# A change to a kernel

A Trainium2 kernel in Tile for eight cores. Each change is traced through the code before it is run; then its result is given, and at the end why.

## The inputs

From the reference program:

~~~python
D_MODEL = 1024
BATCH = 1
SEQ = 512
DEPTH = 2
HEAD_DIM = 64
ROPE_DIMS = HEAD_DIM // 4
ROPE_THETA = 500000.0
Q_BLOCK = 128
CONV_W = 3
CONV_WIDTH = 512
DIFF_HEADS = 4
DIFF_V_DIM = 2 * HEAD_DIM
NSA_HEADS = 8
NSA_GROUPS = 2
NSA_HPG = NSA_HEADS // NSA_GROUPS
CMP_BLOCK = 32
CMP_STRIDE = 16
SEL_BLOCK = 64
SEL_TOPK = 16
N_LOCAL_SEL = 2
WINDOW = 512
PHI_HIDDEN = 128
BRANCH_WIDTH = 512
N_BRANCHES = 3
D_FF = 2816
ALPHA = (2 * DEPTH) ** 0.25
BETA = (8 * DEPTH) ** -0.25
LN_EPS = 1e-5
NEG = -1e30
BIG = 1e30
COL_SIZES = (CONV_WIDTH, CONV_WIDTH, CONV_WIDTH,
             DIFF_HEADS * 2 * HEAD_DIM, DIFF_HEADS * 2 * HEAD_DIM, DIFF_HEADS * DIFF_V_DIM,
             NSA_HEADS * HEAD_DIM, 6 * NSA_GROUPS * HEAD_DIM, N_BRANCHES * NSA_HEADS,
             N_BRANCHES * D_MODEL)
D_IN = sum(COL_SIZES)
SPLIT_POINTS = tuple(int(c) for c in np.cumsum(COL_SIZES)[:-1])
kernel_name = 'hybrid_conv_diffattn_nsa_trunk'
_drawn_inputs = setup_float32
def setup_float32(seed: int = 0) -> dict:
    key = jax.random.key(0)
    k = jax.random.split(key, 20)
    def nrm(kk, shape, scale):
        return jax.random.normal(kk, shape, jnp.float32) * scale
    return {
        'x': nrm(k[0], (BATCH, SEQ, D_MODEL), 1.0),
        'w_in': nrm(k[1], (DEPTH, D_MODEL, D_IN), D_MODEL ** -0.5),
        'conv_a_w': nrm(k[2], (DEPTH, CONV_W, CONV_WIDTH), CONV_W ** -0.5),
        'diff_lambda': nrm(k[3], (DEPTH, 4, HEAD_DIM), 0.1),
        'diff_subln': 1.0 + nrm(k[4], (DEPTH, DIFF_V_DIM), 0.02),
        'nsa_cmp_pos': nrm(k[5], (DEPTH, 2, CMP_BLOCK, HEAD_DIM), 0.1),
        'nsa_phi_w1': nrm(k[6], (DEPTH, 2, CMP_BLOCK * HEAD_DIM, PHI_HIDDEN), (CMP_BLOCK * HEAD_DIM) ** -0.5),
        'nsa_phi_w2': nrm(k[7], (DEPTH, 2, PHI_HIDDEN, HEAD_DIM), PHI_HIDDEN ** -0.5),
        'w_branch': nrm(k[8], (DEPTH, N_BRANCHES, BRANCH_WIDTH, D_MODEL), BRANCH_WIDTH ** -0.5),
        'w_o': nrm(k[9], (DEPTH, D_MODEL, D_MODEL), BETA * D_MODEL ** -0.5),
        'ln1_g': 1.0 + nrm(k[10], (DEPTH, D_MODEL), 0.02),
        'ln1_b': nrm(k[11], (DEPTH, D_MODEL), 0.02),
        'ffn_w_up': nrm(k[12], (DEPTH, D_MODEL, 2 * D_FF), D_MODEL ** -0.5),
        'ffn_conv_w': nrm(k[13], (DEPTH, CONV_W, 2 * D_FF), CONV_W ** -0.5),
        'ffn_conv_b': nrm(k[14], (DEPTH, 2 * D_FF), 0.02),
        'ffn_w_down': nrm(k[15], (DEPTH, D_FF, D_MODEL), BETA * D_FF ** -0.5),
        'ln2_g': 1.0 + nrm(k[16], (DEPTH, D_MODEL), 0.02),
        'ln2_b': nrm(k[17], (DEPTH, D_MODEL), 0.02),
    }
def setup_float32(seed=0):
    import zlib
    import numpy as np
    out = dict(_drawn_inputs(seed))
    spreads = {}
    factors = {'diff_lambda': 6.817, 'diff_subln': 8.0, 'nsa_cmp_pos': 8.0, 'ffn_conv_b': 5.922}
    for name, (base, spread) in spreads.items():
        noise = np.random.default_rng([zlib.crc32(name.encode()), seed]).standard_normal(out[name].shape)
        drawn = base * np.exp(spread * noise) if base else spread * noise
        out[name] = __import__('jax').numpy.asarray(drawn.astype(out[name].dtype))
    for name, factor in factors.items():
        out[name] = (out[name] * factor).astype(out[name].dtype)
    return out
def setup_inputs():
    return {k: jnp.asarray(v).astype(jnp.bfloat16) for k, v in setup_float32(0).items()}
~~~

## The kernel

This version passes the check below. Parts that the changes do not touch are left out, as marked.

~~~python
import math
import ml_dtypes
import numpy as np
import concourse.bass as bass
from concourse import mybir
AF = mybir.ActivationFunctionType
ALU = mybir.AluOpType
AX = mybir.AxisListType
BF = mybir.dt.bfloat16
F32 = mybir.dt.float32
S = 512
D = 1024
DEPTH = 2
DFF = 2816
FC = DFF // 8
ALPHA = (2 * DEPTH) ** 0.25
EPS = 1e-5
NEGM = -1e30
NCMP = 31
ZC = 547
ALL8 = ("core_a", "core_b", "hbm")
DBG = None
def input_shard_spec():
    return {
        "conv_a_w": (None, None, ALL8),
        "w_branch": (None, None, None, ALL8),
        "w_o": (None, None, ALL8),
        "ffn_w_down": (None, ALL8, None),
    }
# ... lines 30 to 68 left out
def kernel(tc, ins, outs):
    nc = tc.nc
    out = outs[0]
    V, A, P, T = nc.vector, nc.scalar, nc.gpsimd, nc.tensor
    pid = nc.sync.partition_id()
    pid_a = nc.scalar.partition_id()
    pid_g = nc.gpsimd.partition_id()
    pid_t = nc.tensor.partition_id()
    pid_v = nc.vector.partition_id()
    grp = pid // 4
    hd = pid // 2
    quad = pid % 4
    tb, tp, tf = _tables()
    tbd = nc.inline_tensor(tb, name="tab_bf")
    tpd = nc.inline_tensor(tp, name="tab_par")
    tfd = nc.inline_tensor(tf, name="tab_f32")
    NTB, NTP, NTF = tb.shape[1], tp.shape[2], tf.shape[1]
    def dbg(name, ap):
        if DBG is not None:
            DBG(nc, name, ap)
    from contextlib import ExitStack
    with ExitStack() as es:
# ... lines 91 to 96 left out
        def MM():
            return pmm.tile([128, 512], F32, tag="mm", name="mm")
        TT = MM
        cb = cpool.tile([128, NTB], BF, name="cb")
        xt = one.tile([128, 4, D], BF, tag="xt", name="xt")
        x = ins["x"]
        nc.scalar.dma_start(out=cb[:, 0:128], in_=tbd[:, 0:128])
        for b in range(4):
            nc.sync.dma_start(out=xt[:, b], in_=x[0, 128 * b : 128 * b + 128, :])
        cp = cpool.tile([128, NTP], BF, name="cp")
        cf = cpool.tile([128, NTF], F32, name="cf")
# ... lines 108 to 112 left out
        nhalf = cpool.tile([128, 2], F32, name="nhalf")
        V.memset(nhalf[:], -0.5)
        yR = [xpool.tile([128, 8, 384], BF, name=f"yR{h}") for h in range(2)]
        mdh = [xpool.tile([128, 4096], BF, name=f"mdh{h}") for h in range(2)]
# ... lines 117 to 119 left out
        gR = [[xpool.tile([128, 8, 256], BF, name=f"gR{n}{h}") for h in range(2)] for n in range(2)]
        sR = [[xpool.tile([128, 8, 4], F32, name=f"sR{n}{h}") for h in range(2)] for n in range(2)]
        cR = [xpool.tile([128, 8, 192], BF, name=f"cR{h}") for h in range(2)]
        shared = [t[:] for grpt in (yR, mdh, *gR, *sR, cR) for t in grpt]
        cc = es.enter_context(tc.collective(replica_groups=[list(range(8))], shared_outs=shared, sems=36))
        semi = [0]
        w_in = ins["w_in"]
        def seg(l, off, wd):
            return w_in[l][:, bass.ds(off, wd)].rearrange("(k p) c -> p k c", p=128)
        def loads(l, s, which, gated):
            def go(dst, src):
                if gated:
                    z = dst
                    while len(z.shape) > 2:
                        z = z[:, 0]
                    V.memset(z[0:1, 0:1], 0.0)
                nc.sync.dma_start(out=dst, in_=src)
            if "wt" in which:
                s.wt = wpool.tile([128, 8, ZC], BF, tag="wt", name=f"wt{l}")
# ... lines 139 to 143 left out
                for c, off, wd in [
                    *((32 * i, grp * 64 + nsa[i] * 32 + 3584, 32) for i in range(3)),
                    (96, 3072 + pid * 64, 64),
                    (160, pid % 2 * 512 + hd * 128 + 1536, 128),
                    (288, 2560 + pid * 64, 64),
                    (352, pid * 64, 64),
                    (416, 512 + pid * 64, 64),
                    (480, 1024 + pid * 64, 64),
                    (544, 4352 + pid * 3, 3),
                ]:
                    go(s.wt[:, :, c : c + wd], seg(l, off, wd))
                    yield
            if "w1" in which:
                s.w1 = wpool.tile([128, 32, 128], BF, tag="w1", name=f"w1_{l}")
                s.w2 = wpool.tile([128, 2, 64], BF, tag="w2", name=f"w2_{l}")
                for kv in range(2):
                    w1s = ins["nsa_phi_w1"][l, kv].rearrange("(j d) h -> d j h", d=64)
                    for j in range(0, 32, 16):
                        go(s.w1[64 * kv : 64 * kv + 64, j : j + 16], w1s[:, j : j + 16])
                        yield
                go(s.w2[:], ins["nsa_phi_w2"][l].rearrange("v h d -> h v d"))
                yield
            if "wg" in which:
                s.wg = wpool.tile([128, 8, 384], BF, tag="wg", name=f"wg{l}")
                for b in range(3):
                    go(s.wg[:, :, 128 * b : 128 * b + 128], seg(l, pid * 128 + (4376 + 1024 * b), 128))
                    yield
            if "br" in which:
                wac = wpool.tile([128, 8, 128], BF, tag="wac", name=f"wac{l}")
                wb = wpool.tile([128, 4, 128], BF, tag="wb", name=f"wb{l}")
                wo = wpool.tile([128, 8, 128], BF, tag="wo", name=f"wo{l}")
                s.br = wac, wb, wo
                w = ins["w_branch"]
                go(wac[0:64], w[l, 0].rearrange("(r p) c -> p r c", p=64))
# ... lines 178 to 183 left out
            if "ffn" in which:
                wu = wpool.tile([128, 8, 768], BF, tag="wu", name=f"wu{l}")
                wd_ = wpool.tile([128, 3, D], BF, tag="wd", name=f"wd{l}")
                s.ffn = wu, wd_
                up = ins["ffn_w_up"][l]
                V.memset(wu[:, :, 384 + FC : 768], 0.0)
                for k in range(0, 8, 4):
                    go(wu[:, k : k + 4, 0:384], up[512 * (k // 4) : 512 * (k // 4) + 512, bass.ds(pid * FC, 384)].rearrange("(k p) c -> p k c", p=128))
                    yield
                    go(
                        wu[:, k : k + 4, 384 : 384 + FC],
                        up[512 * (k // 4) : 512 * (k // 4) + 512, bass.ds(pid * FC + DFF, FC)].rearrange("(k p) c -> p k c", p=128),
                    )
                    yield
                dn = ins["ffn_w_down"][l]
                go(wd_[:, 0:2, :], dn[0:256].rearrange("(t p) c -> p t c", p=128))
                yield
                go(wd_[0:96, 2, :], dn[256:352])
                yield
        class St:
            pass
        L = [St() for _ in range(DEPTH)]
        for i, _ in enumerate(loads(0, L[0], ("wt", "w1", "wg", "br", "ffn"), False)):
            if i == 3:
                nc.sync.dma_start(out=cf[:], in_=tfd[:, :])
            if i == 5:
                nc.sync.dma_start(out=cb[:, 128:NTB], in_=tbd[:, 128:NTB])
                nc.sync.dma_start(out=cp[:], in_=tpd[bass.ds(pid, 1)].rearrange("a p c -> p (a c)"))
        mpar = cp[:, 0:256]
        sel = cp[:, 256:320]
        c16 = cf[:, 0:64].rearrange("p (b f) -> p b f", b=4)
        s16 = cf[:, 64:128].rearrange("p (b f) -> p b f", b=4)
        cval = cf[:, 128:132]
        flg = cpool.tile([128, 3], F32, name="flg")
        cch = cpool.tile([128, 3, 4, 16], F32, name="cch")
        sch = cpool.tile([128, 3, 4, 16], F32, name="sch")
        V.tensor_copy(flg[:], cp[:, 320:323])
        ones_f = cf[:, 132:260]
        c6, s6 = (cf[:, 260 + 192 * i : 452 + 192 * i].rearrange("p (h u d) -> p h u d", h=2, u=6) for i in range(2))
        lnp = [ins["ln1_g"], ins["ln1_b"], ins["ln2_g"], ins["ln2_b"]]
        r1 = one.tile([1, 2 * 192], BF, name="r1")
        P.dma_start(out=r1[:], in_=ins["conv_a_w"].rearrange("l j c -> (l j c)").rearrange("(a f) -> a f", a=1))
        posr = one.tile([32, 2, 2, 64], BF, name="posr")
        P.dma_start(out=posr[:], in_=ins["nsa_cmp_pos"].rearrange("l v j d -> j l v d"))
        lr = one.tile([1, 2, 4, 64], BF, name="lr")
        P.dma_start(out=lr[:], in_=ins["diff_lambda"].rearrange("(a l) v d -> a l v d", a=1))
        rows = one.tile([128, 128], BF, name="rows")
        V.memset(rows[:], 0.0)
        P.dma_start(out=rows[72:74, :], in_=ins["diff_subln"][:, :])
        for i, v in enumerate(lnp):
            P.dma_start(out=rows[16 * i : 16 * i + 16, :], in_=v.rearrange("l (k c) -> (l k) c", c=128))
            P.dma_start(out=rows[64 + 2 * i : 66 + 2 * i, :], in_=v[:, bass.ds(pid_g * 128, 128)])
        rows2 = one.tile([8, 2, FC], BF, name="rows2")
        P.dma_start(
            out=rows2[0:6],
            in_=ins["ffn_conv_w"].rearrange("l j (a c) -> (l j) a c", a=2)[:, :, bass.ds(pid_g * FC, FC)],
        )
        P.dma_start(
            out=rows2[6:8], in_=ins["ffn_conv_b"].rearrange("l (a c) -> l a c", a=2)[:, :, bass.ds(pid_g * FC, FC)]
        )
        xo = one.tile([128, 4, 128], BF, name="xo")
        P.dma_start(
            out=xo[:], in_=x[0][:, bass.ds(pid_g * 128, 128)].rearrange("(b p) c -> p b c", p=128)
        )
        gbo = [cpool.tile([2, 2, 128], BF, name=f"gbo{n}") for n in range(2)]
        for n in range(2):
            for g in range(2):
                P.dma_start(
                    out=gbo[n][g : g + 1],
                    in_=lnp[2 * n + g][:, bass.ds(pid_g * 128, 128)].rearrange("(a l) c -> a l c", a=1),
                )
        gbf = cpool.tile([2, D], BF, name="gbf")
# ... lines 256 to 259 left out
        for k in range(8):
            pt = MM()
            for b in range(4):
                T.matmul(pt[:, 128 * b : 128 * b + 128], xt[:, b, 128 * k : 128 * k + 128], ident, start=True, stop=True)
            V.tensor_copy(gR[1][0][:, k, :], pt[:, 0:256])
            V.tensor_copy(gR[1][1][:, k, :], pt[:, 256:512])
        prm = cpool.tile([128, 128], F32, name="prm")
        fpr = cpool.tile([128, 6, 8], F32, name="fpr")
        gbT = cpool.tile([128, 2, 2, 8, 2], BF, name="gbT")
        caw = cpool.tile([128, 2, 3, 64], BF, name="caw")
        nlam = cpool.tile([128, 2], F32, name="nlam")
        slg = cpool.tile([128, 2], F32, name="slg")
        posT = cpool.tile([128, 2, 32], BF, name="posT")
        diag = [cpool.tile([128, 6, 3, 128], BF, name=f"dg{l}") for l in range(2)]
        def own(ln, gb, l):
            i = 64 + 2 * (2 * ln + gb) + l
            return prm[:, i : i + 1]
        gh = cpool.tile([128, 2], F32, name="gh")
        def fconv(l, au, j, t):
            i = 3 * l + j if j < 3 else 6 + l
            return fpr[:, 3 * au + t, i : i + 1]
        nl = one.tile([1, 2], F32, name="nl")
        def params0():
            lp = one.tile([1, 2, 2, 64], F32, name="lp")
            lr4 = lr[:].rearrange("a l (v w) d -> a l v w d", w=2)
            V.tensor_tensor(lp[:], lr4[:, :, :, 0, :], lr4[:, :, :, 1, :], ALU.mult)
            ls = one.tile([1, 2, 2], F32, name="ls")
            V.tensor_reduce(ls[:], lp[:], AX.X, ALU.add)
            A.activation(ls[:], ls[:], AF.Exp)
            V.tensor_tensor(nl[:], ls[:, :, 1], ls[:, :, 0], ALU.subtract)
            for l in range(2):
                li = 0.8 - 0.6 * math.exp(-0.3 * l)
                V.tensor_scalar(nl[:, l : l + 1], nl[:, l : l + 1], -li, None, ALU.add)
        def params1():
            pt = TT()
            T.matmul(pt[:, 0:384], ones_b[0:1, :], r1[:], start=True, stop=True)
            T.matmul(pt[:, 384:386], ones_f[0:1, :], nl[:], start=True, stop=True)
            for l in range(2):
                T.matmul(pt[:, 400 + 32 * l : 432 + 32 * l], posr[:, l].rearrange("j v d -> j (v d)"), ident[0:32, 0:32], start=True, stop=True)
            V.tensor_copy(caw[:], pt[:, 0:384].rearrange("p (l j c) -> p l j c", l=2, j=3))
            V.tensor_copy(nlam[:], pt[:, 384:386])
            V.tensor_copy(posT[:], pt[:, 400:464].rearrange("p (l j) -> p l j", l=2))
        def params2():
# ... lines 303 to 318 left out
                        gbT[:, ln, :, :, g], prm[:, 32 * ln + 16 * g : 32 * ln + 16 * g + 16].rearrange("p (l k) -> p l k", l=2),
                        2.0 * g - 1.0, None, ALU.mult,
                    )
            for l in range(2):
                li = 0.8 - 0.6 * math.exp(-0.3 * l)
                V.tensor_scalar(slg[:, l : l + 1], prm[:, 72 + l : 73 + l], 1.0 - li, None, ALU.mult)
        def make_diag(l):
            for t in range(6):
                for j in range(3):
                    if j == 1:
                        V.tensor_scalar(diag[l][:, t, j, :], ident, fconv(l, t // 3, j, t % 3), None, ALU.mult)
                    else:
                        A.activation(diag[l][:, t, j, :], ident, AF.Copy, scale=fconv(l, t // 3, j, t % 3))
                yield
        pfq = [iter(())]
        def bcast(dst, src, pfn=3, a2a=False):
            sem = cc.sems[semi[0]]
            semi[0] += 1
            if a2a:
                cc.remote_dma_broadcast_einops(dst, src, remote_sem=sem, rearrange="R p S f -> S p R f")
            else:
                cc.remote_dma_broadcast_einops(dst, src, remote_sem=sem, repeat="R p f -> S p R f")
            cc.wait_inc(sem, 16, acquire=[dst])
            for _ in range(pfn):
                next(pfq[0], None)
        class Norm:
            def __init__(self, l, n, h, col=True):
                self.col = col
                st = work.tile([128, 2, 2], F32, tag="st", name="st")
                V.tensor_reduce(st[:].rearrange("p b s -> p (b s)"), sR[n][h][:].rearrange("p r s -> p s r"), AX.X, ALU.add)
                m2 = work.tile([128, 2], F32, tag="m2", name="m2")
                V.tensor_tensor(m2[:], st[:, :, 0], st[:, :, 0], ALU.mult)
                ve = work.tile([128, 2], F32, tag="ve", name="ve")
                V.scalar_tensor_tensor(ve[:], st[:, :, 1], EPS, m2[:], ALU.add, ALU.subtract)
                self.rstd = work.tile([128, 2], F32, tag="rstd", name="rstd", bufs=4)
                P.tensor_tensor(self.rstd[:], ve[:], nhalf[:, 0:2], ALU.pow)
                self.nsb = work.tile([128, 2, 3], BF, tag="nsb", name="nsb", bufs=4)
# ... lines 356 to 358 left out
            def fin(self):
# ... lines 360 to 369 left out
                self.rows = work.tile([2, 256], BF, tag="lnr", name="lnr", bufs=4)
                V.tensor_copy(self.rows[:], pt[0:2, 256:512])
                if self.col:
                    self.bc = work.tile([128, 256], F32, tag="lbc", name="lbc", bufs=4)
                    A.copy(self.bc[:], pt[:, 0:256])
        def gw(dst, w, ln, l, ncol):
# ... lines 376 to 378 left out
            gc = one.tile([128, 9, 2], BF, tag="gc", name="gc")
# ... lines 380 to 385 left out
                n = ncol - 128 * nf
                V.tensor_copy(gc[0:n, nf], pt[0:n, 2 * nf : 2 * nf + 2])
            yield
            for c0 in range(0, nt, 4):
                pt = MM()
                c1 = min(c0 + 4, nt)
                for c in range(c0, c1):
                    n = min(128, ncol - 128 * c)
                    T.matmul(pt[0:2, 128 * (c - c0) : 128 * (c - c0) + n], gc[0:n, c, :], ident[0:n, 0:n], start=True, stop=True)
                m = min(ncol, 128 * c1) - 128 * c0
                V.tensor_copy(dst[:, 128 * c0 : 128 * c0 + m], pt[0:2, 0:m])
            yield
        def resid_send(l, n, h, ps, scale):
            rg = work.tile([128, 256], BF, tag="rg", name="rg", bufs=4)
            A.activation(rg[:], ps, AF.Copy, scale=own(n, 0, l) if n else gh[:, l : l + 1])
            bcast(gR[n][h][:], rg[:])
            r = work.tile([128, 256], BF, tag="r", name="r")
            A.activation(r[:], ps, AF.Copy, scale=scale)
            sq = work.tile([128, 256], BF, tag="sq", name="sq")
            A.activation(sq[:], ps, AF.Square, scale=scale)
            def send():
                pt = TT()
                for b in range(2):
                    T.matmul(pt[:, 2 * b : 2 * b + 1], r[:, 128 * b : 128 * b + 128], ones_b[:, 0:1], start=True, stop=True)
                    T.matmul(pt[:, 2 * b + 1 : 2 * b + 2], sq[:, 128 * b : 128 * b + 128], ones_b[:, 0:1], start=True, stop=True)
                ss = work.tile([128, 4], F32, tag="ss4", name="ss4", bufs=4)
                V.tensor_scalar(ss[:], pt[:, 0:4], 1.0 / D, None, ALU.mult)
                bcast(sR[n][h][:], ss[:], 0)
            return rg, send
        evi = [0]
        def evac(dst, src, sc=None):
            evi[0] += 1
            if evi[0] % 2:
                if sc is None:
                    V.tensor_copy(dst, src)
                else:
                    V.tensor_scalar(dst, src, sc, None, ALU.mult)
            else:
                A.activation(dst, src, AF.Copy, scale=1.0 if sc is None else sc)
        def layer_tiles(l):
            s = L[l]
            s.vsw = one.tile([128, 4, 2, 65], BF, tag="vsw", name="vsw")
            s.vd = one.tile([128, 4, 129], BF, tag="vd", name="vd")
            s.zc = one.tile([128, 4, 195], BF, tag="zc", name="zc")
            P.memset(s.vsw[:, :, :, 64:65], 1.0)
            P.memset(s.vd[:, :, 128:129], 1.0)
            s.kdT = one.tile([128, 512], BF, tag="kdT", name="kdT")
            s.qdT = one.tile([128, 256], BF, tag="qdT", name="qdT")
            s.kswT = one.tile([128, 512], BF, tag="kswT", name="kswT")
            s.nqT = one.tile([128, 512], BF, tag="nqT", name="nqT")
            s.kcvT = one.tile([128, 512], BF, tag="kcvT", name="kcvT")
            s.yt = one.tile([128, 4, 128], BF, tag="yt", name="yt")
            s.up = one.tile([128, 4, 3, 64], BF, tag="up", name="up")
            s.ng = one.tile([128, 4, 3], F32, tag="ng", name="ng")
            s.tg = one.tile([128, 3, 512], BF, tag="tg", name="tg")
            s.oc = one.tile([128, 4, 64], F32, tag="oc", name="oc")
            s.hb = one.tile([128, 2], F32, tag="hb", name="hb")
            s.hg = one.tile([128, 2, NCMP], BF, tag="hg", name="hg")
            s.kcc = one.tile([64, NCMP], BF, tag="kcc", name="kcc")
            s.xa = work.tile([128, 512], BF, tag="xa", name="xa")
            s.nin = [None, None]
            s.zs = [None, None]
            s.nmid = [None, None]
            s.rg1 = [None, None]
            s.rg2 = [None, None]
        def ffn_tiles(l):
            s = L[l]
            s.hbuf = one.tile([128, 6, 514], BF, tag="xt", name="hbuf")
            P.memset(s.hbuf[:, :, 0:2], 0.0)
            s.xb = work.tile([128, 512], BF, tag="xa", name="xb")
            s.gbu = one.tile([2, 768], BF, tag="gbu", name="gbu")
            return gw(s.gbu, s.ffn[0], 0, l, 768)
        def fold_in(l):
            s = L[l]
            s.gbz = one.tile([2, ZC], BF, name="gbz")
            s.gbg = one.tile([2, 384], BF, name="gbg")
            yield from gw(s.gbz, s.wt, 1, l - 1, ZC)
            yield from gw(s.gbg, s.wg, 1, l - 1, 384)
        def ropes():
            for i in range(3):
                V.tensor_scalar(cch[:, i], c16, -1.0, flg[:, i : i + 1], ALU.add, ALU.mult)
                V.tensor_scalar(sch[:, i], s16, flg[:, i : i + 1], None, ALU.mult)
            V.tensor_scalar(cch[:], cch[:], 1.0, None, ALU.add)
        def Z(l, h):
            s = L[l]
            xh = gR[1][h]
            zc = s.zc
            zs = work.tile([128, 960], BF, tag="zs", name="zs")
            s.zs[h] = zs
            zch = zs[:, 0:192].rearrange("p (u d b) -> p u b d", u=3, b=2)
            znv = zs[:, 192:704]
            def mm(pt, b, k0=0, k1=8):
                for k in range(k0, k1):
                    T.matmul(pt[:, 0:352], xh[:, k, 128 * b : 128 * b + 128], s.wt[:, k, 0:352], start=(k == 0), stop=(k == 7 and l == 0))
            def mc(pt, b, k0=0, k1=8):
                for k in range(k0, k1):
                    T.matmul(
                        pt[:, 256 * b : 256 * b + 195], xh[:, k, 128 * b : 128 * b + 128], s.wt[:, k, 352:547],
                        start=(k == 0 and b == 0), stop=(k == 7 and l == 0), skip_group_check=True,
                    )
            def ln(o, b, c0, c1):
                if l > 0:
                    T.matmul(o, s.nin[h].rows[:, 128 * b : 128 * b + 128], s.gbz[:, c0:c1], start=False, stop=True, skip_group_check=c0 > 0)
                    return s.nin[h].rstd[:, b : b + 1]
                return None
            def close(pt, b):
                sc = ln(pt[:, 0:352], b, 0, 352)
                evac(zch[:, :, b, :], pt[:, 0:96].rearrange("p (u d) -> p u d", u=3), sc)
                evac(zs[:, 320 + 128 * b : 448 + 128 * b], pt[:, 160:288], sc)
                n2 = zs[:, 192 + 64 * b : 256 + 64 * b], zs[:, 576 + 64 * b : 640 + 64 * b]
                evac(n2[0], pt[:, 96:160], sc)
                evac(n2[1], pt[:, 288:352], sc)
            def rope(z, c, sn, n):
                ta = work.tile([128, 6, 16], F32, tag="ropa", name="ropa", bufs=1).rearrange(n, b=2)
                tb2 = work.tile([128, 6, 16], F32, tag="ropb", name="ropb", bufs=1).rearrange(n, b=2)
                V.tensor_tensor(ta, z[..., 0:16], c, ALU.mult)
                V.tensor_tensor(tb2[..., 0:8], z[..., 8:16], sn[..., 0:8], ALU.mult)
                V.tensor_tensor(tb2[..., 8:16], z[..., 0:8], sn[..., 8:16], ALU.mult)
                V.tensor_tensor(z[..., 0:16], ta, tb2, ALU.add)
# ... lines 505 to 511 left out
                s.nin[h] = Norm(l - 1, 1, h)
            yield
            p1 = MM()
            mm(p1, 1)
            if l == 0:
                close(p1, 1)
            yield
            pc = MM()
            mc(pc, 0)
            if l > 0:
                s.nin[h].fin()
                close(p0, 0)
                close(p1, 1)
            bs = slice(2 * h, 2 * h + 2)
            rope(zch, cch[:, :, bs], sch[:, :, bs], "p (u b) d -> p u b d")
            bcast(cR[h][:], zs[:, 0:192])
            rope(zs[:, 192:576].rearrange("p (a b d) -> p a b d", a=3, b=2), *(w[:, h].rearrange("p (a b) d -> p a b d", b=2) for w in (c6, s6)), "p (a b) d -> p a b d")
            bcast(hR[h], zs[:, 320:704])
            nq = zs[:, 192:320].rearrange("p (b d) -> p b d", b=2)
            V.tensor_copy(zs[:, 704:960].rearrange("p (b r d) -> p b r d", b=2, r=2), nq.unsqueeze(2).broadcast_to([128, 2, 2, 64]))
            yield
            mc(pc, 1)
            for b in range(2):
                sc = ln(pc[:, 256 * b : 256 * b + 195], b, 352, 547)
                evac(zc[:, 2 * h + b, :], pc[:, 256 * b : 256 * b + 195], sc)
            yield
        def ZT(l, h):
            s = L[l]
            vsw, vd = s.vsw, s.vd
            hs = slice(256 * h, 256 * h + 256)
            cf_ = cR[h][:].rearrange("p r f -> p (r f)")
            hf_ = hR[h].rearrange("p r f -> p (r f)")
            p0, p1, p2 = MM(), MM(), MM()
            def gt(b, i):
                return cf_[:, bass.DynSlice(pid_t // 4 * 768 + (256 * i + b), 128, step=2)]
            def ht(b, q):
                return hf_[:, bass.ds(pid_t // 2 * 768 + (384 * q + 128 * b), 128)]
            for b in range(2):
                T.matmul(p0[:, 128 * b : 128 * b + 128], gt(b, 0), ident, start=True, stop=True)
            for b in range(2):
                T.matmul(
                    p0[:, 256 + 128 * b : 384 + 128 * b], s.zs[h][:, 704 + 128 * b : 832 + 128 * b], ident,
                    start=True, stop=True,
                )
            V.tensor_copy(s.kcvT[:, hs], p0[:, 0:256])
            A.copy(s.nqT[:, hs], p0[:, 256:512])
            for b in range(2):
                T.matmul(p2[:, 64 * b : 64 * b + 64], ht(b, 0), sel, start=True, stop=True)
            for b in range(2):
                T.matmul(p1[:, 256 + 128 * b : 384 + 128 * b], ht(b, 1), ident, start=True, stop=True)
            V.tensor_copy(s.qdT[:, 128 * h : 128 * h + 128], p2[:, 0:128])
            A.copy(s.kdT[:, hs], p1[:, 256:512])
            for b in range(2):
                T.matmul(p1[:, 128 * b : 128 * b + 128], gt(b, 1), ident, start=True, stop=True)
            A.copy(s.kswT[:, hs], p1[:, 0:256])
            V.tensor_copy(
                vsw[:, 2 * h : 2 * h + 2, :, 0:64],
                cf_[:, bass.ds(pid_v // 4 * 768 + 512, 256)].rearrange("p (w d b) -> p b w d", w=2, b=2),
            )
            hv = hf_[:, bass.ds(pid_v // 2 * 768, 768)].rearrange("p (q f) -> p q f", q=2)[:, :, 256:384]
            V.tensor_copy(vd[:, 2 * h : 2 * h + 2, 0:128].rearrange("p b (q d) -> p b q d", q=2), hv.rearrange("p q (b d) -> p b q d", b=2))
            yield
        def XA(l, h):
            s = L[l]
            hs = slice(256 * h, 256 * h + 256)
            pt = MM()
            if l == 0:
                for b in range(2):
                    T.matmul(pt[:, 128 * b : 128 * b + 128], xo[:, 2 * h + b, :], ident, start=True, stop=True)
                A.activation(s.xa[:, hs], pt[:, 0:256], AF.Copy, scale=2.0 * ALPHA)
            else:
                T.matmul(pt[:, 0:256], ident, L[l - 1].rg2[h][:], start=True, stop=False)
                T.matmul(pt[:, 0:256], gbo[1][:, l - 1, :], s.nin[h].rows[:], start=False, stop=True)
                V.scalar_tensor_tensor(s.xa[:, hs], pt[:, 0:256], 2.0 * ALPHA, s.nin[h].bc[:], ALU.mult, ALU.mult)
        def CONV(l, h):
            s = L[l]
            zc, up = s.zc, s.up
            uu = work.tile([128, 2, 64], BF, tag="uu", name="uu")
# ... lines 590 to 596 left out
            for b in range(2):
                B = 2 * h + b
                po = pt[:, 64 * b : 64 * b + 64]
                T.matmul(po, ident, up[:, B, 2, :], start=True, stop=False)
                T.matmul(po, sh1, up[:, B, 1, :], start=False, stop=False)
                if B > 0:
                    T.matmul(po, cr1, up[:, B - 1, 1, :], start=False, stop=False)
                    T.matmul(po, cr2, up[:, B - 1, 0, :], start=False, stop=False)
                T.matmul(po, sh2, up[:, B, 0, :], start=False, stop=True)
            V.tensor_tensor(
                s.yt[:, 2 * h : 2 * h + 2, 0:64],
# ... lines 608 to 614 left out
        def CMP(l, h):
# ... lines 616 to 620 left out
            for j in range(32):
                for kv in range(2):
                    sl = slice(64 * kv, 64 * kv + 64)
                    T.matmul(ph[kv][:, 0:nn], s.w1[sl, j, :], s.kcvT[sl, j + 16 * n0 : j + 16 * (n1 - 1) + 1 : 16], start=(j == 0), stop=(j == 31))
            if h == 0:
                for kv in range(2):
                    sl = slice(64 * kv, 64 * kv + 64)
                    for j in range(32):
                        T.matmul(ph[kv][:, 32:33], s.w1[sl, j, :], posT[sl, l, j : j + 1], start=(j == 0), stop=(j == 31))
                for kv in range(2):
                    V.tensor_copy(s.hb[:, kv : kv + 1], ph[kv][:, 32:33])
# ... lines 632 to 634 left out
            vcc = work.tile([NCMP, 65], BF, tag="vcc", name="vcc")
# ... lines 636 to 644 left out
            for b in range(2):
                B = B0 + b
                T.matmul(p4[:, b, :], s.nqT[0:64, 128 * B : 128 * B + 128], s.kcc[:, 0:n1], start=True, stop=False)
                T.matmul(p4[:, b, :], ident, cmpm[:, B, 0:n1], start=False, stop=True)
            mx = work.tile([128, 2], F32, tag="cmx", name="cmx")
            V.tensor_reduce(mx[:], p4, AX.X, ALU.max)
            sc_ = work.tile([128, 2, NCMP], F32, tag="csc", name="csc")
            V.tensor_tensor(sc_[:, :, 0:n1], p4, mx[:].unsqueeze(2).broadcast_to([128, 2, n1]), ALU.subtract)
            pc = work.tile([128, 2, NCMP], BF, tag="cpc", name="cpc")
# ... lines 654 to 658 left out
            pcT = work.tile([NCMP, 256], BF, tag="pcT", name="pcT")
# ... lines 660 to 665 left out
            rc = work.tile([128, 2], F32, tag="crc", name="crc")
# ... lines 667 to 671 left out
        def ATT(l, h):
            s = L[l]
            ys = work.tile([128, 384], BF, tag="ys", name="ys")
            units = [(0, 2 * h), (0, 2 * h + 1), (1, 0)]
            def par_(u):
                kind, B = u
                if kind == 0:
                    return s.nqT, slice(128 * B, 128 * B + 128), s.kswT, B + 1
                return s.qdT, slice(128 * h, 128 * h + 128), s.kdT, 2 * (h + 1)
            def S_(u):
# ... lines 682 to 688 left out
                for w in range(2):
                    T.matmul(s2[w][:, nk - mn : nk], ident, mk, start=False, stop=True, skip_group_check=True)
                nm = work.tile([128, 2], BF, tag="nm", name="nm", bufs=3)
                for w in range(2):
                    V.tensor_reduce(nm[:, w : w + 1], s2[w][:, 0:nk], AX.X, ALU.max, negate=True)
                return nm
            def ST_(u, nm):
# ... lines 696 to 699 left out
                for w in range(2):
# ... lines 701 to 704 left out
                    for j in range(nmb):
                        c = nk - 128 * nmb + 128 * j
                        T.matmul(st[w][:, c : c + 128], mk[:, 128 * j : 128 * j + 128], ident, start=False, stop=True, skip_group_check=True)
                for j in range(nkb):
                    for w in range(2):
                        sl = slice(64 * w, 64 * w + 64)
                        T.matmul(
                            st[w][:, 128 * j : 128 * j + 128], kT[sl, 128 * j : 128 * j + 128], qT[sl, qs],
                            start=False, stop=True, skip_group_check=True,
                        )
                pT = work.tile([128, 2, 512], BF, tag="pT", name="pT")
# ... lines 716 to 718 left out
            def AV_(u, pT):
# ... lines 720 to 729 left out
                cs = work.tile([128, 2], F32, tag="cs", name="cs")
                V.reciprocal(cs[:], po2[:, :, dv - 1])
                if u[0] == 0:
                    B = u[1]
                    V.tensor_tensor(cs[:], cs[:], s.ng[:, B, 1:3], ALU.mult)
                    t1 = work.tile([128, 64], F32, tag="t1", name="t1")
# ... lines 736 to 739 left out
                t1 = work.tile([128, 128], F32, tag="t1d", name="t1d")
                V.tensor_scalar(t1[:], po2[:, 1, 0:128], cs[:, 1:2], None, ALU.mult)
                od = work.tile([128, 128], F32, tag="od", name="od")
                V.scalar_tensor_tensor(od[:], po2[:, 0, 0:128], cs[:, 0:1], t1[:], ALU.mult, ALU.add)
                sq = work.tile([128, 128], F32, tag="sqd", name="sqd")
                ssd = work.tile([128, 1], F32, tag="ssd", name="ssd")
                A.activation(sq[:], od[:], AF.Square, accum_out=ssd[:])
                return od, ssd
            def RMS(od, ssd):
                V.tensor_scalar(ssd[:], ssd[:], 1.0 / 128, EPS, ALU.mult, ALU.add)
                P.tensor_tensor(ssd[:], ssd[:], nhalf[:, 0:1], ALU.pow)
                ob = work.tile([128, 128], BF, tag="ob", name="ob")
                V.tensor_scalar(ob[:], od[:], ssd[:], None, ALU.mult)
                return ob
            def OUT(u, ob):
                pt = TT()
                if u[0] == 0:
                    b = u[1] - 2 * h
                    T.matmul(pt[:, 0:128], s.yt[:, u[1], :], ident, start=True, stop=True)
                    evac(ys[:, 128 * b : 128 * b + 128], pt[:, 0:128])
                else:
                    T.matmul(pt[:, 0:128], ob[:], ident, start=True, stop=True)
                    V.tensor_scalar(ys[:, 256:384], pt[:, 0:128], slg[:, l : l + 1], None, ALU.mult)
# ... lines 763 to 784 left out
        def G(l, h):
            s = L[l]
            xh = gR[1][h]
            gs = slice(256 * h, 256 * h + 256)
            for g0, ng in ((0, 2), (2, 1)):
                pt = MM()
                for g in range(ng):
                    for k in range(8):
                        T.matmul(
                            pt[:, 256 * g : 256 * g + 256], s.wg[:, k, 128 * (g0 + g) : 128 * (g0 + g) + 128], xh[:, k, :],
                            start=(k == 0 and g == 0), stop=(k == 7 and l == 0), skip_group_check=True,
                        )
                    if l > 0:
                        T.matmul(
                            pt[:, 256 * g : 256 * g + 256], s.gbg[:, 128 * (g0 + g) : 128 * (g0 + g) + 128], s.nin[h].rows[:],
                            start=False, stop=True, skip_group_check=True,
                        )
                    if g + 1 < ng:
                        yield
                p2 = pt[:, 0 : 256 * ng].rearrange("p (g f) -> p g f", g=ng)
                tt = s.tg[:, g0 : g0 + ng, gs]
                if l > 0:
                    V.tensor_tensor(tt, p2, s.nin[h].bc[:].unsqueeze(1).broadcast_to([128, ng, 256]), ALU.mult)
                    A.activation(tt, tt, AF.Tanh, scale=0.5)
                else:
                    A.activation(tt, p2, AF.Tanh, scale=0.5)
                yield
        def BR(l, h):
# ... lines 813 to 821 left out
            for hh in range(4):
                T.matmul(
                    pb.rearrange("p (i q) -> p i q", q=2), wb[:, hh, :],
                    y[:, 2 * hh : 2 * hh + 2, 256:384].rearrange("p q i -> p i q"), start=False, stop=(hh == 3), skip_group_check=True,
                )
            ms = []
            for g, pp in ((0, pa), (2, pcx), (1, pb)):
                m = work.tile([128, 256], BF, tag=f"m{g}", name=f"m{g}")
# ... lines 830 to 833 left out
            mo = work.tile([128, 256], BF, tag="mo", name="mo")
            V.tensor_tensor(mo[:], ms[0][:], ms[2][:], ALU.add)
            bcast(mR[h], mo[:])
            dbg(f"mo{l}{h}", mo[:])
        late = []
        def stats():
            while late:
                late.pop(0)()
        def WO(l, h):
            s = L[l]
            pt = MM()
            T.matmul(pt[:, 0:256], ident, s.xa[:, 256 * h : 256 * h + 256], start=True, stop=False)
            for r in range(8):
                T.matmul(pt[:, 0:256], s.br[2][:, r, :], mR[h][:, r, :], start=False, stop=(r == 7))
            s.rg1[h], send = resid_send(l, 0, h, pt[:, 0:256], 0.5)
            dbg(f"rg1{l}{h}", s.rg1[h][:])
            late.append(send)
        def FFN(l, h):
            s = L[l]
            wu, wd = s.ffn
            hbuf = s.hbuf
            hs = slice(256 * h, 256 * h + 256)
            xh = gR[0][h]
            ff = work.tile([128, 3, 256], BF, tag="ff", name="ff")
            ga = work.tile([128, 3, 256], BF, tag="ga", name="ga")
            def uo(t, q0=0, q1=2, pt=None):
                pt = pt or MM()
                for q in range(q0, q1):
                    for k in range(8):
                        c = 384 * q + 128 * t
                        T.matmul(
                            pt[:, 256 * q : 256 * q + 256], wu[:, k, c : c + 128], xh[:, k, :],
                            start=(k == 0 and q == 0), stop=False, skip_group_check=True,
                        )
                return pt
            def uc(pt, t):
                nrm = s.nmid[h]
                for q in range(2):
                    c = 384 * q + 128 * t
                    T.matmul(pt[:, 256 * q : 256 * q + 256], s.gbu[:, c : c + 128], nrm.rows[:], start=False, stop=True, skip_group_check=True)
                V.tensor_tensor(
                    hbuf[:, t : t + 4 : 3, 2 + 256 * h : 258 + 256 * h], pt[:].rearrange("p (q f) -> p q f", q=2),
                    nrm.bc[:].unsqueeze(1).broadcast_to([128, 2, 256]), ALU.mult,
                )
            def cv(t):
                pt = MM()
                for q in range(2):
                    for j in range(3):
                        T.matmul(
                            pt[:, 256 * q : 256 * q + 256], diag[l][:, 3 * q + t, j, :], hbuf[:, 3 * q + t, 256 * h + j : 256 * h + j + 256],
                            start=(j == 0), stop=(j == 2),
                        )
                A.activation(ga[:, t, :], pt[:, 0:256], AF.Gelu, bias=fconv(l, 0, 3, t))
                V.scalar_tensor_tensor(ff[:, t, :], pt[:, 256:512], fconv(l, 1, 3, t), ga[:, t, :], ALU.add, ALU.mult)
# ... lines 888 to 901 left out
            pt = TT()
            T.matmul(pt[:, 0:256], ident, s.rg1[h][:], start=True, stop=False)
            T.matmul(pt[:, 0:256], gbo[0][:, l, :], s.nmid[h].rows[:], start=False, stop=True)
            V.scalar_tensor_tensor(s.xb[:, hs], pt[:, 0:256], ALPHA, s.nmid[h].bc[:], ALU.mult, ALU.mult)
            for t in range(3):
                cv(t)
                yield
            ds = work.tile([128, 8, 256], BF, tag="ds", name="ds")
            pts = []
            def dn(i, t):
                kt = 128 if t < 2 else 96
                for q in range(2):
                    c = 128 * (2 * i + q)
                    T.matmul(
                        pts[i][:, 256 * q : 256 * q + 256], wd[0:kt, t, c : c + 128], ff[0:kt, t, :],
                        start=(t == 0 and q == 0), stop=(t == 2), skip_group_check=True,
                    )
# ... lines 919 to 925 left out
            for i in range(4):
                dn(i, 2)
                evac(ds[:, 2 * i : 2 * i + 2, :], pts[i][:].rearrange("p (q f) -> p q f", q=2))
            bcast(dR[h], ds[:], a2a=True)
            dbg(f"ds{l}{h}", ds[:])
            dbg(f"xb{l}{h}", s.xb[:, hs])
            yield
        def RED(l, h):
            s = L[l]
            pt = MM()
            T.matmul(pt[:, 0:256], ident, s.xb[:, 256 * h : 256 * h + 256], start=True, stop=False)
            for r in range(8):
                T.matmul(pt[:, 0:256], ident, dR[h][:, r, :], start=False, stop=(r == 7))
            s.rg2[h], send = resid_send(l, 1, h, pt[:, 0:256], 1.0)
            dbg(f"rg2{l}{h}", s.rg2[h][:])
            late.append(send)
        def FIN(h):
            xh = gR[1][h]
            pts = []
            for i in range(4):
                b, c = divmod(i, 2)
                pt = MM()
                for k in range(4):
                    T.matmul(
                        pt[:, 128 * k : 128 * k + 128], xh[:, 4 * c + k, 128 * b : 128 * b + 128], ident,
                        start=(k == 0), stop=True, skip_group_check=True,
                    )
                pts.append(pt)
                if i == 0:
                    nrm = Norm(DEPTH - 1, 1, h, col=False)
                    yield
            nrm.fin()
            yield
            for b in range(2):
                ob = work.tile([128, D], BF, tag="fin", name="fin")
                for c in range(2):
                    pt = pts[2 * b + c]
                    T.matmul(pt[:], nrm.rows[:, 128 * b : 128 * b + 128], gbf[:, 512 * c : 512 * c + 512], start=False, stop=True, skip_group_check=True)
                    if c:
                        V.tensor_scalar(ob[:, 512:1024], pt[:], nrm.rstd[:, b : b + 1], None, ALU.mult)
                    else:
                        A.activation(ob[:, 0:512], pt[:], AF.Copy, scale=nrm.rstd[:, b : b + 1])
                B = 2 * h + b
                (nc.sync if b == 0 else nc.scalar).dma_start(out=out[0, 128 * B : 128 * B + 128, :], in_=ob[:])
            yield
        from itertools import chain
        def once(f):
            f()
            yield
        def seq(*parts):
            return chain.from_iterable(once(p) if callable(p) else p for p in parts)
        def drain(*parts):
            for _ in seq(*parts):
                pass
        def weave(dense, sparse, n=1):
            for _ in dense:
                for _ in range(n):
                    next(sparse, None)
        def both(dense, other, n=1):
            for _ in dense:
                for _ in range(n):
                    next(other, None)
                yield
        def at(dense, events):
            todo = list(events)
            for i, _ in enumerate(dense):
                for e in [e for e in todo if e[0] == i + 1]:
                    todo.remove(e)
                    e[1]()
                yield
            for e in todo:
                e[1]()
        M = mybir.EngineType
        es.enter_context(tc.manual_schedule(engines={M.PE, M.Activation, M.DVE, M.Pool}))
        def sparse(l, h):
            c, a = CMP(l, h), ATT(l, h)
            cv_ = CONV(l, h)
            next(cv_)
            yield
            for step in (cv_, c, a), (c, a), (c,), (a,), (c,), (c,), (a,), (a,), (a,):
                for g in step:
                    next(g, None)
                yield
        def rr(a, b, stop=False):
            while True:
                n = 0
                for g in (a, b):
                    try:
                        next(g)
                    except StopIteration:
                        if stop and g is a:
                            return
                        continue
                    n += 1
                    yield
                if not n:
                    return
        fold = iter(())
        for l in range(DEPTH):
            last = l + 1 == DEPTH
            layer_tiles(l)
            sa, sb = sparse(l, 0), sparse(l, 1)
            if l == 0:
                params0()
                ropes()
                drain(at(Z(0, 0), [(3, params1)]))
                XA(0, 0)
                drain(at(Z(0, 1), [(3, params2)]))
                XA(0, 1)
                drain(ZT(0, 0))
                next(sa)
                dg = make_diag(0)
                weave(both(G(0, 0), dg), sa)
                drain(ZT(0, 1))
                weave(both(G(0, 1), dg), rr(sa, sb))
                drain(dg)
            else:
                drain(at(Z(l, 0), [(1, lambda: drain(fold)), (3, lambda: RED(l - 1, 1)), (4, stats)]))
                XA(l, 0)
                g0 = G(l, 0)
                next(g0)
                next(g0)
                drain(ZT(l, 0))
                weave(g0, sa)
                drain(pfq[0])
                weave(Z(l, 1), sa)
                g1 = G(l, 1)
                next(g1)
                next(sa)
                next(g1)
                drain(ZT(l, 1))
                weave(g1, rr(sa, sb))
            nl_ = l + 1
            pfq[0] = iter(()) if last else chain(
                loads(nl_, L[nl_], ("wt", "wg", "w1", "br"), True), loads(nl_, L[nl_], ("ffn",), True)
            )
            drain(rr(sa, sb, True))
            if l > 0:
                XA(l, 1)
            fg = ffn_tiles(l)
            next(fg)
            BR(l, 0)
            for _ in range(3):
                next(sb, None)
                next(fg, None)
            WO(l, 0)
            next(sb, None)
            stats()
            next(sb, None)
            dg = iter(()) if last else make_diag(1)
            weave(at(FFN(l, 0), [(3, lambda: BR(l, 1)), (7, lambda: WO(l, 1)), (8, stats)]), sb, 2)
            drain(sb)
            fold = iter(()) if last else seq(dg, fold_in(l + 1))
            weave(at(FFN(l, 1), [(3, lambda: RED(l, 0)), (4, stats)]), fold, 1)
        f0 = FIN(0)
        next(f0)
        next(f0)
        RED(DEPTH - 1, 1)
        stats()
        drain(f0)
        drain(FIN(1))
~~~

## The check

Each version is built for the chip and then run in the instruction-level simulator with its race detector on. The run must end, and the outputs must be finite and agree with the reference within bounds. A version can fail by a data race, a semaphore race, a deadlock, NaN or inf, wrong values, a read of memory that it has not written, or a refusal by the build. The simulator fills memory that was never written with NaN and refuses most reads of bytes that still belong to an earlier tile. Tile gives a tile its slot at its first write; tiles of one tag take their slots in the order in which the code first writes them, while other ready work may be reordered; a deadlock over slots is found when the kernel is built.

## Change 1, to the kernel above

~~~diff
--- before.py
+++ after.py
@@ -203,12 +203,12 @@
         class St:
             pass
         L = [St() for _ in range(DEPTH)]
-        for i, _ in enumerate(loads(0, L[0], ("wt", "w1", "wg", "br", "ffn"), False)):
-            if i == 3:
+        for i, _ in enumerate(loads(0, L[0], ("wt", "wg"), False)):
+            if i == 5:
                 nc.sync.dma_start(out=cf[:], in_=tfd[:, :])
-            if i == 5:
+                nc.sync.dma_start(out=cp[:], in_=tpd[bass.ds(pid, 1)].rearrange("a p c -> p (a c)"))
+            if i == 9:
                 nc.sync.dma_start(out=cb[:, 128:NTB], in_=tbd[:, 128:NTB])
-                nc.sync.dma_start(out=cp[:], in_=tpd[bass.ds(pid, 1)].rearrange("a p c -> p (a c)"))
         mpar = cp[:, 0:256]
         sel = cp[:, 256:320]
         c16 = cf[:, 0:64].rearrange("p (b f) -> p b f", b=4)
@@ -331,7 +331,7 @@
                         A.activation(diag[l][:, t, j, :], ident, AF.Copy, scale=fconv(l, t // 3, j, t % 3))
                 yield
         pfq = [iter(())]
-        def bcast(dst, src, pfn=3, a2a=False):
+        def bcast(dst, src, pfn=4, a2a=False):
             sem = cc.sems[semi[0]]
             semi[0] += 1
             if a2a:
@@ -398,7 +398,7 @@
         def resid_send(l, n, h, ps, scale):
             rg = work.tile([128, 256], BF, tag="rg", name="rg", bufs=4)
             A.activation(rg[:], ps, AF.Copy, scale=own(n, 0, l) if n else gh[:, l : l + 1])
-            bcast(gR[n][h][:], rg[:])
+            bcast(gR[n][h][:], rg[:], 0)
             r = work.tile([128, 256], BF, tag="r", name="r")
             A.activation(r[:], ps, AF.Copy, scale=scale)
             sq = work.tile([128, 256], BF, tag="sq", name="sq")
@@ -410,7 +410,7 @@
                     T.matmul(pt[:, 2 * b + 1 : 2 * b + 2], sq[:, 128 * b : 128 * b + 128], ones_b[:, 0:1], start=True, stop=True)
                 ss = work.tile([128, 4], F32, tag="ss4", name="ss4", bufs=4)
                 V.tensor_scalar(ss[:], pt[:, 0:4], 1.0 / D, None, ALU.mult)
-                bcast(sR[n][h][:], ss[:], 0)
+                bcast(sR[n][h][:], ss[:])
             return rg, send
         evi = [0]
         def evac(dst, src, sc=None):
@@ -524,7 +524,7 @@
                 close(p1, 1)
             bs = slice(2 * h, 2 * h + 2)
             rope(zch, cch[:, :, bs], sch[:, :, bs], "p (u b) d -> p u b d")
-            bcast(cR[h][:], zs[:, 0:192])
+            bcast(cR[h][:], zs[:, 0:192], 0)
             rope(zs[:, 192:576].rearrange("p (a b d) -> p a b d", a=3, b=2), *(w[:, h].rearrange("p (a b) d -> p a b d", b=2) for w in (c6, s6)), "p (a b) d -> p a b d")
             bcast(hR[h], zs[:, 320:704])
             nq = zs[:, 192:320].rearrange("p (b d) -> p b d", b=2)
@@ -1026,21 +1026,24 @@
             layer_tiles(l)
             sa, sb = sparse(l, 0), sparse(l, 1)
             if l == 0:
+                pfq[0] = chain(loads(0, L[0], ("w1", "br"), True), loads(0, L[0], ("ffn",), True))
                 params0()
                 ropes()
                 drain(at(Z(0, 0), [(3, params1)]))
                 XA(0, 0)
                 drain(at(Z(0, 1), [(3, params2)]))
                 XA(0, 1)
+                dg = make_diag(0)
+                g0 = both(G(0, 0), dg)
+                next(g0)
                 drain(ZT(0, 0))
-                next(sa)
-                dg = make_diag(0)
-                weave(both(G(0, 0), dg), sa)
+                next(sa, None)
+                weave(g0, sa)
                 drain(ZT(0, 1))
                 weave(both(G(0, 1), dg), rr(sa, sb))
                 drain(dg)
             else:
-                drain(at(Z(l, 0), [(1, lambda: drain(fold)), (3, lambda: RED(l - 1, 1)), (4, stats)]))
+                drain(at(Z(l, 0), [(1, lambda: drain(fold)), (2, lambda: RED(l - 1, 1)), (4, stats)]))
                 XA(l, 0)
                 g0 = G(l, 0)
                 next(g0)
@@ -1056,8 +1059,9 @@
                 drain(ZT(l, 1))
                 weave(g1, rr(sa, sb))
             nl_ = l + 1
+            drain(pfq[0])
             pfq[0] = iter(()) if last else chain(
-                loads(nl_, L[nl_], ("wt", "wg", "w1", "br"), True), loads(nl_, L[nl_], ("ffn",), True)
+                loads(nl_, L[nl_], ("wt", "wg", "w1", "br"), True)
             )
             drain(rr(sa, sb, True))
             if l > 0:
@@ -1077,6 +1081,8 @@
             drain(sb)
             fold = iter(()) if last else seq(dg, fold_in(l + 1))
             weave(at(FFN(l, 1), [(3, lambda: RED(l, 0)), (4, stats)]), fold, 1)
+            if not last:
+                pfq[0] = chain(pfq[0], loads(nl_, L[nl_], ("ffn",), True))
         f0 = FIN(0)
         next(f0)
         next(f0)
~~~

### Trace

1. Hunks in order.
 - Startup loads: only `("wt", "wg")` are loaded ungated. `cf` and `cp` move to trip 5 and the rest of `cb` to trip 9, all on the sync queue.
 - `bcast` default `pfn` goes from 3 to 4.
 - In `resid_send`, the `gR` send pulls 0 prefetch steps and the `sR` send pulls 4.
 - In `Z`, the `cR` send pulls 0.
 - Layer 0: `pfq[0]` holds gated `w1`, `br`, `ffn`. `make_diag(0)` and the first step of `G(0, 0)` go ahead of `ZT(0, 0)`.
 - Layer 1: `RED(l - 1, 1)` moves from event 3 to event 2.
 - `drain(pfq[0])` is added; the layer 1 queue loses `ffn`, which is chained on after `FFN(0, 1)`.

2. Startup trips. The `wt` loop has ten entries, each with a `yield`, and `wg` has three, so `i` reaches at least 12. The tests `i == 5` and `i == 9` both fire. The writes of `cf`, `cp` and `cb[:, 128:NTB]` are still issued before `V.tensor_copy(flg[:], cp[:, 320:323])` and every later table read. No read lost its writer. Lines 139 to 143 of `loads` are hidden; further yields there would only raise the count.

3. Is `s.w1` set before `CMP(0, 0)` reads it? `w1` takes 2 x 2 + 1 = 5 steps, the fifth issuing `s.w2`. `bcast(hR[h], zs[:, 320:704])` pulls 4 in `Z(0, 0)` and 4 in `Z(0, 1)`, so 8 in all. `sa` starts after both, and its first step is only `next(cv_)`. All five `w1`/`w2` steps are therefore issued before the first CMP step, and three steps of what follows. The memset in `go` and the following DMA write the same tile, so the pair is tracked. These are the first tiles of their tags, so no older tile must be released.

4. Are `s.br` and `s.ffn` of layer 0 set in time? `drain(pfq[0])` stands before the queue is replaced, ahead of `ffn_tiles(l)` and `BR(l, 0)`. `wu[:, :, 384 + FC : 768]` covers columns 736 to 767 and the DMAs cover 0 to 735. `wd_[0:96, 2, :]` matches `kt = 96`. Fully written before first use.

5. Can a faster prefetch make a layer 1 memset wait for a layer 0 weight that is read later? DVE keeps program order under `manual_schedule`, so such a wait could hang. The order inside `loads` is `wt` 1–10, `w1` 11–15, `wg` 16–18, then `br` from 19. The pull sites after the assignment need counting, and the `yR` send is hidden. The sends per layer are `cR`, `hR`, `yR`, `mR`, `gR` twice, `sR` twice and `dR`, for two halves: 18. Two layers use 36, and `sems=36`, which fits one `yR` send per half.

6. Count at 4 each, with `yR` at the default:
 - `yR[0]` 4, `BR(0, 0)` 8, `yR[1]` 12.
 - `stats` after `WO(0, 0)` 16, `BR(0, 1)` 20, `stats` after `WO(0, 1)` 24, `dR[0]` 28.
 
 Step 11 (`w1`) comes in the `yR[1]` send. By then `sb` has passed its CMP steps (step 9 below), so the readers of layer 0's `w1` precede it. `wt` and `wg` of layer 0 were last read in `Z(0, 1)` and `G(0, 1)`.

7. `br` is tighter. Step 19 begins `wac` inside the `bcast(mR[h], mo[:])` that ends `BR(0, 1)`, after that call's `wac` and `wb` reads. `wo` must not be written before `WO(0, 1)` reads `s.br[2]`. Through step 20 only two `br` steps have run. Their split is in hidden lines of `loads`, so whether `wo` can be step 20 is not printed. The natural split into `wac`, `wb`, `wo` puts it at 21 or later. That lies in `stats` at event 8, after `WO(0, 1)` at event 7. `resid_send` now pulls 0 at the `gR` send. No cycle is shown.

8. `fold_in(1)` needs `wt` and `wg`, which means 18 steps. It starts behind the six steps of `make_diag(1)` during `FFN(0, 1)`, when 28 pulls have been made; even without the two `yR` sends the count is 20. Layer 1's `ffn` is now chained only after the `FFN(0, 1)` weave, so its `wu` and `wd` memsets follow every layer 0 read of those tiles. Its six steps are pulled in `Z(1, 0)` and `stats`, and the kept `drain(pfq[0])` empties the rest.

9. `sparse` order. `G` yields three times; one is consumed before `ZT(0, 0)`, so `sa` has made 1 + 2 = 3 steps at `ZT(0, 1)`, where it had made 4. `weave(both(G(0, 1), dg), rr(sa, sb))` gives sa4, sb1, sa5. The drain gives sa6, sb2, sa7, sb3, sa8, sb4, sa9, sb5, sa10, sb6. Next come sb7 to sb9 in the three-trip loop, so the fifth `c` step of `sb` (sb7) precedes `WO(0, 0)`. `dg` gets 3 + 3 = 6 steps, all of `make_diag(0)`, and `params2` wrote `fpr` earlier.

10. PSUM. `G(0, 0)` leaves one `mm` tile open across `ZT(0, 0)`, which opens three; `CONV` follows before `g0` resumes. `FIN` already holds four while `RED`, `stats` and `fin` take more, so at least five slots exist; the three ZT tiles close inside ZT. At `ZT(0, 1)`, three tiles open with `sa` at step 3. In layer 1, `Z(1, 1)` has `p0`, `p1` and `pc` open with `sa` also at step 3 (g0's one remaining trip, then two). That load is one the kernel already carries.

11. Does `sb` running one step earlier hurt? Its first CMP and ATT steps now precede `sa`'s fifth CMP step, and sb3 meets `sa` at its third ATT step rather than its fourth. `nm` has `bufs=3`; `pT` takes its pool's default, which is not printed. The bodies of ATT, ST_ and CMP that would show how many are live are partly left out. `kcc` and `hg` are shared per layer and ordered by Tile in code order. A slot cycle here is possible but not shown.

12. `RED(0, 1)` at event 2 runs with `p0` and `p1` open and before `pc`, one open tile fewer than before. It sends into `gR[1][1]`, while `Z(1, 0)` reads `gR[1][0]`. A peer can only reach this send after receiving this core's `dR[1]`, which follows its `G(0, 1)` reads on TensorE; the Trainium skill says matmuls start and complete in program order. `send` still waits in `late` until event 4, so `sR[1][1]` is untouched sooner. The number of sends is unchanged, so semaphore indices stay within 36.

13. Forecast. Every moved load has its write issued before its first read, and each layer 1 memset follows the printed layer 0 readers. The riskiest new access is the layer 1 `br` prefetch reaching into `BR(0, 1)`; the `bcast` at the end of `BR` and the zero pull in `resid_send` close it as far as printed. What remains is a slot deadlock from the shifted `sa`/`sb` interleaving, which no visible line establishes. A pass is the likelier result.

Verdict before the run: it passes the check (chance of passing: 74 in 100).

### Result

The version passed the check.

## Why change 1 passed

A near version deadlocked:

~~~text
concourse.bass_interp.DeadlockException: Deadlock detected!
Tile wu1_1551 (needed by I-1553, InstMemset from kernel.py::189) is waiting for a slot of tag 'wu' of pool 'wts' (bufs=1); all of that tag's slots are held by wu0_854.
If the tiles on a line above must be live at the same time, raise bufs= for their tag or give some of them another tag.
Core 0, ins I-1554, InstMemset from kernel.py::135 deadlocked waiting for instruction I-1553, InstMemset from kernel.py::189 to start in instruction I-1554
Core 0, ins I-1555, InstDMACopy from kernel.py::136 deadlocked waiting for instruction I-1554, InstMemset from kernel.py::135 to complete in instruction I-1555
[cut]
~~~

From that version to this one:

~~~diff
--- before.py
+++ after.py
@@ -1062,5 +1062,5 @@
             drain(pfq[0])
             pfq[0] = iter(()) if last else chain(
-                loads(nl_, L[nl_], ("wt", "wg", "w1", "br"), True), loads(nl_, L[nl_], ("ffn",), True)
+                loads(nl_, L[nl_], ("wt", "wg", "w1", "br"), True)
             )
             drain(rr(sa, sb, True))
@@ -1082,4 +1082,6 @@
             fold = iter(()) if last else seq(dg, fold_in(l + 1))
             weave(at(FFN(l, 1), [(3, lambda: RED(l, 0)), (4, stats)]), fold, 1)
+            if not last:
+                pfq[0] = chain(pfq[0], loads(nl_, L[nl_], ("ffn",), True))
         f0 = FIN(0)
         next(f0)
~~~

The easiest break was the layer 1 `ffn` prefetch. Its first step runs `V.memset(wu[:, :, 384 + FC : 768], 0.0)` on DVE, and `wu` has one slot.

In the near version `ffn` stood in the queue behind 10 + 5 + 3 steps and the partly hidden `br` steps. With `pfn=4`, and one `yR` send per half as `sems=36` fits, 28 pulls are made by the end of `FFN(0, 0)` and 32 by `stats` at event 4 of `FFN(0, 1)`. The message says `wu1_1551` waits for the slot held by `wu0_854`, and the memset I-1554 waits for I-1553 to start. `wu0` is still read by the `uo` matmuls of `FFN(0, 1)`, and DVE work such as the `hbuf` write in `uc` sits behind the blocked memset in manual order. Since the slot never comes free, some of those matmuls must wait on such work; the printed lines do not show which. One slot per tag comes from the message (`bufs=1`), the order from the code's `manual_schedule`.

The passing version adds `pfq[0] = chain(pfq[0], loads(nl_, L[nl_], ("ffn",), True))` only after the `FFN(l, 1)` weave, so every layer 0 read of `wu` precedes the memset.

The kernel before the change had `ffn` in the queue too. There `pfn=3`, with no pull at the `sR` sends, gave 21 pulls by the end of `FFN(0, 0)` and 24 before the `dR` send that ends `FFN(0, 1)`, the last three in `RED(0, 0)` at event 3. The left-out `br` and `FFN` lines do not show whether these stop short of the `wu` step or reach it only after the last `uo` matmuls.

On a chip. No chip run of this version is shown, and a pass in the simulator leaves that open.

The trace in hindsight. The forecast was right. Step 8 decided it: the `wu` memset now follows every layer 0 read of that tile, and step 5 had asked the right question about gated memsets. Steps 1 and 12 are each false in a detail. Step 1 says that `cp` moves to trip 5, but it was already there; only `cf` and the rest of `cb` move. Step 12 says that `RED(0, 1)` now meets one open tile fewer: by the printed yields, event 3 came after `close(p0, 0)` and `close(p1, 1)` with only `pc` open, so two open tiles at event 2 are one more, not one fewer. Recounted and holding: 18 steps before `br`, 28 pulls (20 without `yR`), six `ffn` steps, 36 sends. Step 13 names the `br` prefetch as the riskiest access; the near run shows that the `wu` memset was the one that breaks. Steps 6 and 7 rest on left-out lines for the `yR` sends and the `br` split, and step 11 on left-out ATT and CMP lines. The pass settles, for this build and simulator run, the slot doubts of steps 10 and 11 and the `wo` doubt of step 7.

To carry over. When a change speeds up a prefetch that writes single-slot tags through an engine kept in program order, count the pulls and check that the first write to each tag is issued after the last read of the old tile.
